# A change to a kernel

A Trainium2 kernel in Tile. Each change is traced through the code before it is run; then its result is given, and at the end why.

## The inputs

From the reference program:

~~~python
D_MODEL = 1024
BATCH = 1
SEQ = 256
DEPTH = 1
N_META = 16
EPS = 1e-6
BLOCK = 128
D_RNN = D_MODEL
RG_BLOCKS = 8
RG_BS = D_RNN // RG_BLOCKS
CONV_W = 4
RG_C = 8.0
MLA_HEADS = 16
Q_LORA = 384
KV_LORA = 256
QK_NOPE = 64
QK_ROPE = 32
V_DIM = 64
ROPE_BASE = 10000.0
PEER_HEADS = 8
PEER_NKEYS = 128
PEER_EXPERTS = PEER_NKEYS * PEER_NKEYS
PEER_QDIM = 256
PEER_TOPK = 16
IN_SIZES = (D_RNN, D_RNN, Q_LORA, KV_LORA, QK_ROPE, D_MODEL, D_MODEL)
IN_SPLITS = tuple(int(s) for s in np.cumsum(IN_SIZES)[:-1])
D_IN = int(sum(IN_SIZES))
DEPTH_2 = 2
N_A_LAYERS = DEPTH_2 // 2
N_B_LAYERS = DEPTH_2 - N_A_LAYERS
D_FF = ((8 * D_MODEL // 3) + 127) // 128 * 128
CONV_WIDTH = 31
HEAD_DIM = 128
N_HEADS = D_MODEL // HEAD_DIM
MOBA_BLOCK = 256
MOBA_TOPK = 3
Q_CHUNK = 32
RMS_EPS = 1e-6
LN_EPS = 1e-5
MACARON_WEIGHT = 0.5
NEG_INF = -1e30
_drawn_inputs = setup_inputs
def setup_inputs(seed=0):
    out = dict(first_inputs(seed))
    for name, value in second_inputs(seed + 1).items():
        if name != "x":
            out[name + "_2"] = value
    return out
def setup_inputs(seed=0):
    import zlib
    import numpy as np
    out = dict(_drawn_inputs(seed))
    spreads = {}
    factors = {'norm1_g': 3.36,
     'rg_ba': 8.0,
     'rg_bx': 6.246,
     'q_norm_g': 6.457,
     'kv_norm_g': 6.664,
     'final_g': 4.05,
     'ffn_norm_post_2': 3.606,
     'mix_norm_pre_2': 3.025,
     'mix_norm_post_2': 2.845,
     'conv_ln_b_2': 2.671,
     'kv_norm_2': 4.657,
     'norm2_g': 5.156,
     'conv_b_in_2': 4.89,
     'conv_b_dw_2': 3.556}
    for name, (base, spread) in spreads.items():
        noise = np.random.default_rng([zlib.crc32(name.encode()), seed]).standard_normal(out[name].shape)
        drawn = base * np.exp(spread * noise) if base else spread * noise
        out[name] = __import__('jax').numpy.asarray(drawn.astype(out[name].dtype))
    for name, factor in factors.items():
        out[name] = (out[name] * factor).astype(out[name].dtype)
    return out
~~~

## The kernel

This version passes the check below. Parts that the changes do not touch are left out, as marked.

~~~python
import math
from contextlib import ExitStack
import numpy as np
import concourse.bass as bass
import concourse.tile as tile
from concourse import mybir
F32 = mybir.dt.float32
F32R = mybir.dt.float32r
BF16 = mybir.dt.bfloat16
I32 = mybir.dt.int32
U32 = mybir.dt.uint32
AF = mybir.ActivationFunctionType
ALU = mybir.AluOpType
AX = mybir.AxisListType
PSUM = bass.MemoryType.PSUM
D = 1024
NM = 16
T = 256
TT = NM + T
NFF = 11
NEG = -1e30
EPS = 1e-6
G_NORM1, G_NORM2, G_FINAL, G_FPRE, G_FPOST, G_MPRE, G_MPOST, G_KV, G_BOUT = 0, 1, 2, 3, 7, 11, 13, 15, 16
P_CW, P_CB, P_BA, P_BX, P_LAM, P_BIN, P_DB, P_LG, P_LB, P_DW = 0, 4, 5, 6, 7, 8, 10, 11, 12, 13
# ... lines 25 to 33 stand in the diff
    nc = tc.nc
    with ExitStack() as ctx:
        try:
            _body(nc, tc, ctx, a, out, dbg)
        except Stop:
            pass
def _body(nc, tc, ctx, a, out, dbg):
    def pool(stack, name, bufs=1, space=None):
        cm = tc.tile_pool(name=name, bufs=bufs) if space is None else tc.tile_pool(name=name, bufs=bufs, space=space)
        p = cm.__enter__()
        stack.callback(cm.__exit__, None, None, None)
        return p
    def dump(name, ap):
        if dbg is not None and name in dbg:
            nc.sync.dma_start(dbg[name], ap)
    def stop(name):
        if dbg is not None and dbg.get("stop") == name:
            raise Stop()
    gp = pool(ctx, "glob")
    pp = pool(ctx, "psum", space=PSUM)
    def ps(tag):
        return pp.tile([128, 512], F32, name=tag, tag=tag, bufs={"pm": 2, "pt": 2, "pa": 4}[tag])
    def load_const(name, shape, src, dt=F32):
# ... lines 57 to 63 stand in the diff
    iota = load_const("iota", [128, 128], a["iota"])
    pv = load_const("pv", [128, NPV, 8], a["pv"])
    mhalf = gp.tile([128, 1], F32, name="mhalf")
    nc.vector.memset(mhalf, -0.5)
    small = pool(ctx, "small")
    class Stream:
        def __init__(self):
            self.pools = [(gp, 2, 3)]
            self.reset()
        def reset(self):
# ... lines 74 to 80 stand in the diff
            p, k = self.rseq[self.ri % len(self.rseq)]
            self.ri += 1
            raw = p.tile([128, 2048], F32, name="raw", tag=f"raw{k}", bufs=self.pools[k][1])
            dst = raw[:, :n]
            if len(src.shape) == 3:
                dst = dst.rearrange("p (c w) -> p c w", c=src.shape[1])
            nc.sync.dma_start(dst, src)
# ... lines 88 to 96 stand in the diff
                nc.vector.tensor_tensor(out=lo, in0=r, in1=hi.bitcast(F32), op=ALU.subtract)
                res.append((hi, lo))
            return res
    st = Stream()
    def cut(pair, c):
        return tuple(v.rearrange("p (c w) -> p c w", c=c) for v in pair)
# ... lines 103 to 107 left out
    def split_to(hi, lo, src):
        nc.scalar.activation(hi, src, AF.Copy)
        nc.vector.tensor_tensor(out=lo, in0=src, in1=hi.bitcast(F32), op=ALU.subtract)
    def rstd(parts, n, wk, rows=128, mul=None, eps=EPS):
        k = len(parts)
        ss = small.tile([128, 2], F32, name="ss", tag="ss", bufs=4)
        for i, p in enumerate(parts):
            sq = wk.tile([128, D], BF16, name="sq", tag="sq", bufs=1)
            nc.scalar.activation(sq[:rows, :p.shape[-1]], p, AF.Square, accum_out=ss[:rows, i:i + 1])
        r = small.tile([128, 1], F32, name="rs", tag="rs", bufs=4)
        if k == 2:
            nc.vector.tensor_tensor(out=r[:rows], in0=ss[:rows, 0:1], in1=ss[:rows, 1:2], op=ALU.add)
            src = r
        else:
            src = ss
        nc.vector.tensor_scalar(r[:rows], src[:rows, 0:1], 1.0 / n, eps, ALU.mult, ALU.add)
        r2 = small.tile([128, 1], F32, name="rr", tag="rr", bufs=6)
        nc.gpsimd.tensor_tensor(out=r2[:rows], in0=r[:rows], in1=mhalf[:rows], op=ALU.pow)
        if mul is not None:
            nc.vector.tensor_scalar(r2[:rows], r2[:rows], mul, None, ALU.mult)
        return r2
    def gain(i, wk, n=D, src=None, bufs=2):
        g = wk.tile([128, n], F32, name="gain", tag=f"gain{n}", bufs=bufs)
        s = a["gains"][i] if src is None else src
        nc.sync.dma_start(g, s.partition_broadcast(128))
        return g
    def transposes(src, nblk, dst_fn, rows=128):
        for b in range(0, nblk, 4):
            n = min(4, nblk - b)
            p = ps("pt")
# ... lines 138 to 145 left out
    def norm_T(src, g, hi, lo, off, wk, rows=128):
        r = rstd([src], D, wk, rows)
        xn = wk.tile([128, D], F32, name="xn", tag="xn", bufs=1)
        nc.vector.scalar_tensor_tensor(out=xn[:rows], in0=src, scalar=r[:rows], in1=g[:rows], op0=ALU.mult, op1=ALU.mult)
        transposes(xn, 8, to_pair(hi, lo, off, rows), rows)
    def gemm_i(srcs, rhs, evac, n, off=0, tag="pa"):
        for r, src in enumerate(srcs):
            p = [ps(tag) for _ in range(2)]
            for u, pair in enumerate(st.units(src)):
                wh, wl = cut(pair, 4)
                for cc in range(4):
                    c = u * 4 + cc
                    for ob in range(2):
                        s = slice(ob * 128, ob * 128 + 128)
                        mm3(p[ob][:, :n], (wh[:, cc, s], wl[:, cc, s]),
# ... lines 161 to 167 stand in the diff
        def go(c, pair, t):
            for half in range(2):
                s = slice(half * 512, half * 512 + 512)
# ... lines 171 to 177 stand in the diff
                    late.append((c, pair))
                else:
                    go(c, pair, 1)
        return acc, lambda: [go(c, pair, 1) for c, pair in late]
    def rows_src(w, n):
        v = w.rearrange("(n c p) d -> n p c d", c=2, p=128)
        return [v[i] for i in range(n)]
    def xt_tile():
        return gp.tile([128, 8, 256], F32R, name="xT", tag="xT", bufs=2)
    with ExitStack() as s1:
        bp = pool(s1, "b1")
        def S(shape, dt=F32, name="S"):
            t = bp.tile([128, 2200], dt, name=name, tag="S", bufs=13)
            n = 1
            for v in shape[1:]:
                n *= v
            v = t[:shape[0], :n]
            if len(shape) == 3:
                v = v.rearrange("p (c w) -> p c w", c=shape[1])
            return v
        def tmp(name, shape, bufs=2, dt=F32):
            return bp.tile(shape, dt, name=name, tag=name, bufs=bufs)
# ... lines 200 to 208 left out
        tiles = ((0, NM), (NM, 128), (NM + 128, 128))
# ... lines 210 to 218 left out
        nc.scalar.activation(az, az, AF.Exp, scale=-1.0)
# ... lines 220 to 253 left out
        def rope_rows(dst1, dst2, x1, x2, ri, n, heads):
            cs = rope[ri][:n, 0:16]
            sn = rope[ri][:n, 16:32]
            t1 = tmp("ropet", [128, 3, 256], 1)
# ... lines 258 to 267 left out
            p = {i: ps("pm" if len(tl) == 2 else "pa") for i in tl}
# ... lines 269 to 281 left out
        def ev_ckv(i, p):
# ... lines 283 to 291 left out
            pt = ps("pt")
# ... lines 293 to 310 left out
                p = ps("pa")
# ... lines 312 to 338 left out
        kT = [S([96, 8, TT], F32, f"kT{i}") for i in range(2)]
# ... lines 340 to 342 left out
            p = ps("pa")
# ... lines 344 to 357 left out
        wv = st.units(a["wkv"])
# ... lines 359 to 361 left out
                p = ps("pa")
# ... lines 363 to 371 left out
            pq = [ps("pm") for _ in range(2)]
# ... lines 373 to 381 left out
        qT = [S([96, 8, T], F32, f"qT{i}") for i in range(2)]
        for t in range(2):
            x1, x2 = qr[t][:, :, 64:80], qr[t][:, :, 80:96]
            rope_rows(x1, x2, x1, x2, t + 1, 128, 16)
            for h in range(0, 16, 4):
                pt = ps("pt")
# ... lines 388 to 394 left out
        gg = S([128, 8, T], F32, "gg")
# ... lines 396 to 399 left out
        for _ in rsteps:
# ... lines 401 to 409 left out
        scale = 96.0 ** -0.5
        orow = S([128, 2, D], F32, "orow")
        for h in range(16):
            if h % 2 == 0:
                k = h // 2
                gemm_i([a["win"][8 + k]], n1, ev_raw(sgr if k < 4 else sga, 2 * (k % 4)), T, NM)
            for t in range(2):
                nk = 144 + 128 * t
                nt = t + 1
                sp = ps("pm")
                nc.tensor.matmul(sp[:, :nk], qT[h // 8][:, h % 8, t * 128:(t + 1) * 128], kT[h // 8][:, h % 8, :nk], start=True, stop=True)
                sc = tmp("sc", [128, TT], 3)
                mxv = small.tile([128, 1], F32, name="mxv", tag="mxv", bufs=4)
                ms = mask[:, 0:144] if t == 0 else mask[:, 144:144 + TT]
# ... lines 424 to 430 stand in the diff
                    nc.tensor.transpose(pt[:, j * 128:(j + 1) * 128], sc[:, NM + j * 128:NM + (j + 1) * 128], ident)
                nc.tensor.transpose(pt[:NM, nt * 128:(nt + 1) * 128], sc[:, 0:NM], ident)
                pT = tmp("pT", [128, 3, 128], 2)
                nc.vector.tensor_copy(pT[:, :nt, :], pt[:, :nt * 128].rearrange("p (j t) -> p j t", j=nt))
                nc.scalar.activation(pT[:NM, 2, :], pt[:NM, nt * 128:(nt + 1) * 128], AF.Copy)
                po = ps("pa")
                hs = slice(h * 64, h * 64 + 64)
                for j in range(nt):
                    nc.tensor.matmul(po[:, :64], pT[:, j, :], vA[:, j, hs], start=j == 0, stop=False)
                nc.tensor.matmul(po[:, :64], pT[:NM, 2, :], vM[:, hs], start=False, stop=True)
                nc.vector.tensor_scalar(orow[:, t, hs], po[:, :64], rsum, None, ALU.mult)
# ... lines 442 to 456 stand in the diff
        oT = (S([128, 8, T], F32R, "oTh"), S([128, 8, T], F32R, "oTl"))
        for t in range(2):
            transposes(orow[:, t, :], 8, to_pair(oT[0], oT[1], t * 128, 128))
        mT = (xt_tile(), xt_tile())
        def ev_att(b, p):
            nc.vector.tensor_tensor(out=sga[:, b, :], in0=p, in1=sga[:, b, :], op=ALU.mult)
# ... lines 463 to 497 stand in the diff
        gemm_i([a["wpq"][i] for i in range(8)], xT, ev_q, T)
        for t in range(2):
            for g4 in range(4):
                p = ps("pm")
# ... lines 502 to 528 stand in the diff
                V.match_replace(wk1, Tv[:, h, k, 0:8], src, -3.4e38)
                yield
# ... lines 531 to 537 stand in the diff
                for i0, ni, nj, o in CAND:
                    d = dst[:, :, o:o + ni * nj].rearrange("p h (i j) -> p h i j", i=ni)
                    V.tensor_tensor(out=d, in0=bc(src[:, :, 0, i0:i0 + ni], nj),
                                    in1=src[:, :, 1, 0:nj].unsqueeze(2).to_broadcast([128, 8, ni, nj]), op=ALU.add)
                yield
            for h in range(8):
                c = cand[:, h, :]
                wk1 = wks[h % 2]
                V.max(tsv[:, h, 0:8], c)
                V.max_index(posu[:, h, 0:8], tsv[:, h, 0:8], c)
                V.match_replace(wk1[:, :NCAND], tsv[:, h, 0:8], c, -3.4e38)
# ... lines 549 to 558 stand in the diff
                V.tensor_tensor(out=eq, in0=eq, in1=cidx[:, h, :].unsqueeze(1).to_broadcast([128, 16, NCAND]), op=ALU.mult)
                V.tensor_reduce(fidx[:, h, :], eq, AX.X, ALU.add)
                yield
            f2 = fidx.rearrange("p h k -> p (h k)")
            V.tensor_copy(sli[:, 0], f2)
            V.tensor_scalar(sli[:, 1], sli[:, 0], 127, None, ALU.bitwise_and)
            V.tensor_scalar(sli[:, 0], sli[:, 0], 7, None, ALU.logical_shift_right)
            V.tensor_scalar(sl[:, 0].rearrange("p h k -> p (h k)"), sli[:, 0], -1.0, None, ALU.mult)
            V.tensor_copy(sl[:, 1].rearrange("p h k -> p (h k)"), sli[:, 1])
            yield
            e = sl[:, 2]
            V.tensor_tensor(out=e, in0=tsv, in1=tsv[:, :, 0:1].to_broadcast([128, 8, 16]), op=ALU.subtract)
            nc.scalar.activation(e, e, AF.Exp)
            sm = small.tile([128, 8], F32, name="sm", tag="sm", bufs=2)
            V.tensor_reduce(sm, e, AX.X, ALU.add)
            V.reciprocal(sm, sm)
            V.tensor_tensor(out=e, in0=e, in1=sm.unsqueeze(2).to_broadcast([128, 8, 16]), op=ALU.mult)
            yield
            p = ps("pt")
            for j in range(3):
# ... lines 579 to 620 stand in the diff
        ch = None
        late = []
        def vgo(ai, pair, cpair, t):
            for half in range(2):
                s = slice(half * 512, half * 512 + 512)
                ts_ = slice(t * 128, t * 128 + 128)
                mm3(acc[t][half], (cpair[0][:, ts_], cpair[1][:, ts_]), (pair[0][:, s], pair[1][:, s]), ai == 0, ai == 127)
        for n in range(64):
            if n % 2 == 0:
                ch = gp.tile([128, 2, 4, T], F32R, name="ch", tag="xT", bufs=2)
                split_to(ch[:, 0], ch[:, 1], C[:, 2 * n:2 * n + 4, :])
            for u, pair in enumerate(st.units(pvv[n])):
# ... lines 633 to 653 stand in the diff
        st.reset()
        def tmp(name, shape, bufs=2, dt=F32):
            return bp.tile(shape, dt, name=name, tag=name, bufs=bufs)
        def t256(name):
            return bp.tile([128, 256], F32, name=name, tag="t256", bufs=7)
        def Q(shape, dt=F32, name="Q"):
            t = bp.tile([128, 2048], dt, name=name, tag="Q", bufs=5)
            n = 1
            for v in shape[1:]:
                n *= v
            v = t[:shape[0], :n]
# ... lines 665 to 676 stand in the diff
                s = slice(half * 512, half * 512 + 512)
# ... lines 678 to 686 stand in the diff
                p = {t: ps("pm") for t in tl}
                for c in range(8):
                    pair = cut(guw[f][c // 2], 2)
                    for t in tl:
                        ts_ = slice(t * 128, t * 128 + 128)
                        mm3(p[t], (xT[0][:, c, ts_], xT[1][:, c, ts_]), (pair[0][:, c % 2, :], pair[1][:, c % 2, :]), c == 0, c == 7)
                for t in tl:
                    sg = t256("sg")
                    h = t256("hh")
# ... lines 696 to 702 left out
            def DN(t, f):
                hp = hT[t, f]
                for b in range(2):
                    pair = dnw[f][b]
# ... lines 707 to 709 left out
            pd = [[ps("pa") for _ in range(2)] for _ in range(2)]
# ... lines 711 to 713 left out
            for f in range(NFF):
                load(f)
                if f < last:
# ... lines 717 to 724 left out
                    dnw[f] = st.units(w[f, 2])
                else:
                    GU((0,), f)
                    DN(0, f - 1)
                    TR(0, f)
# ... lines 730 to 752 stand in the diff
        W30 = T + 30
        ud = tmp("ud", [128, 4, W30], 1)
        uh = Q([128, 4, W30], F32R, "uh")
        ul = Q([128, 4, W30], F32R, "ul")
        nc.vector.memset(ud[:, :, 0:30], 0.0)
        nc.vector.tensor_copy(uh[:, :, 0:30], ud[:, :, 0:30])
# ... lines 759 to 764 stand in the diff
        nc.vector.tensor_copy(dwh, split_w)
# ... lines 766 to 776 stand in the diff
            i = DVC.index(b)
            o = cv[:, b, :]
            nc.vector.tensor_scalar(o, ud[:, i, 0:T], pv[:, P_DW, b:b + 1], pv[:, P_DB, b:b + 1], ALU.mult, ALU.add)
            for k in range(1, 31):
                nc.vector.scalar_tensor_tensor(out=o, in0=ud[:, i, k:k + T], scalar=pv[:, P_DW + k, b:b + 1], in1=o, op0=ALU.mult, op1=ALU.add)
                if k % 8 == 0:
                    yield
            yield
        def ev_cin(b, k, p):
# ... lines 786 to 788 left out
            sg = t256("sg")
            nc.scalar.activation(sg, p, AF.Sigmoid, bias=pv[:, P_BIN + 1, b:b + 1])
            if b in DVC:
                o = ud[:, DVC.index(b), 30:]
            else:
                o = t256("up")
            nc.vector.scalar_tensor_tensor(out=o, in0=ev_cin.a, scalar=pv[:, P_BIN, b:b + 1], in1=sg, op0=ALU.add, op1=ALU.mult)
            if b not in DVC:
                i = PEC.index(b)
                split_to(uh[:, i, 30:], ul[:, i, 30:], o)
        def dv_chain():
# ... lines 800 to 838 stand in the diff
                s = slice(half * 512, half * 512 + 512)
                nc.vector.tensor_tensor(out=yr[:, s], in0=acc[t][half], in1=bout[:, s], op=ALU.add)
            r = rstd([yr], D, bp)
# ... lines 842 to 871 stand in the diff
        orow = Q([128, 2, D], F32, "orow2")
        for h in range(8):
            for t in range(2):
                nk = 128 * (t + 1)
                sp = ps("pm")
                nc.tensor.matmul(sp[:, :nk], qT[:, h, t * 128:(t + 1) * 128], kT[:, h, :nk], start=True, stop=True)
                sc = t256("sc2")
                mxv = small.tile([128, 1], F32, name="mxv", tag="mxv", bufs=4)
                av = al[:, 0:128] if t == 0 else al[:, 128:384]
                nc.vector.scalar_tensor_tensor(out=sc[:, :nk], in0=av, scalar=2.0 ** -(h + 1), in1=sp[:, :nk], op0=ALU.mult, op1=ALU.add)
                nc.vector.tensor_reduce(mxv, sc[:, :nk], AX.X, ALU.max, negate=True)
                rsum = small.tile([128, 1], F32, name="rsum", tag="rsum", bufs=4)
                nc.scalar.activation(sc[:, :nk], sc[:, :nk], AF.Exp, bias=mxv, accum_out=rsum)
                nc.vector.reciprocal(rsum, rsum)
                pt = ps("pt")
                for j in range(t + 1):
                    nc.tensor.transpose(pt[:, j * 128:(j + 1) * 128], sc[:, j * 128:(j + 1) * 128], ident)
                pT = tmp("pT2", [128, 2, 128], 3)
                nc.vector.tensor_copy(pT[:, :t + 1, :], pt[:, :nk].rearrange("p (j t) -> p j t", j=t + 1))
                po = ps("pa")
                hs = slice(h * 128, h * 128 + 128)
# ... lines 893 to 911 stand in the diff
    def cols(w, width=256):
        k, n = w.shape
        return np.ascontiguousarray(w.reshape(k // 128, 128, n // width, width).transpose(2, 1, 0, 3)).reshape(n // width, 128, -1)
    d = {}
    d["x"] = g["x"][0]
# ... lines 917 to 924 left out
    wk = g["w_ukv"][0].reshape(2, 128, 16, 128)
# ... lines 926 to 946 left out
    ffn = np.empty((4, 11, 3, 128, 2048), f32)
# ... lines 948 to 982 left out
~~~

## The check

Each version is built for the chip and then run in the instruction-level simulator with its race detector on. The run must end, and the outputs must be finite and agree with the reference within bounds. A version can fail by a data race, a semaphore race, a deadlock, NaN or inf, wrong values, a read of memory that it has not written, or a refusal by the build. The simulator fills memory that was never written with NaN and refuses most reads of bytes that still belong to an earlier tile. Tile gives a tile its slot at its first write; tiles of one tag take their slots in the order in which the code first writes them, while other ready work may be reordered; a deadlock over slots is found when the kernel is built. The race detector takes semaphore waits and drains, with what follows from them, as order. Queue order serves between TensorE's matmuls and transposes, except in the row-tile case below; on another engine it does not order a compute instruction's write after an earlier compute instruction's read, whatever the distance. It also counts as data races, when nothing orders them, two engines on one PSUM bank and 32-partition quadrant, reads included; two matmuls from different row tiles of one tiling mode into one bank and quadrant; and two Pool instructions in which different Q7 cores both read or both write the same 16 partitions, the cores being counted from each operand's start partition. A wait on an engine's compute instruction covers its earlier compute instructions. Most reads of SBUF or PSUM bytes last written under another tensor's name are refused, padding included.

## Change 1, to the kernel above

~~~diff
--- before.py
+++ after.py
@@ -25,9 +25,10 @@
 NPV = P_DW + 31
 CAND = ((0, 1, 16, 0), (1, 1, 8, 16), (2, 1, 5, 24), (3, 1, 4, 29), (4, 1, 3, 33), (5, 3, 2, 36), (8, 8, 1, 42))
 NCAND = 50
-SPLIT = 64
-HSTEP = 3
-VSTEP = 2
+NACT = 2
+S0A, S0B = 19, 39
+S1A, S1B = 40, 62
+R0STEP, R1STEP = 4, 4
 class Stop(Exception):
     pass
 def body(tc, a, out, dbg=None):
@@ -57,7 +58,11 @@
         t = gp.tile(shape, dt, name=name)
         nc.sync.dma_start(t, src)
         return t
-    X = [gp.tile([128, D], F32, name=f"x{t}") for t in range(2)]
+    def x_tile():
+        return gp.tile([128, D], F32, name="x", tag="x", bufs=2)
+    X = [x_tile() for _ in range(2)]
+    dp = pool(ctx, "dram", space=bass.MemoryType.DRAM)
+    xd = dp.tile([128, 2, D], F32, name="xd")
     for t in range(2):
         nc.sync.dma_start(X[t], a["x"][t * 128:(t + 1) * 128])
     ident = load_const("ident", [128, 128], a["ident"])
@@ -74,7 +79,7 @@
             self.rseq = [(p, k) for k, (p, r, w) in enumerate(self.pools) for _ in range(r)]
             self.wseq = [(p, k) for k, (p, r, w) in enumerate(self.pools) for _ in range(w)]
             self.ri = self.wi = 0
-        def units(self, src, shape=None):
+        def units(self, src, alloc=None):
             n = 1
             for s in src.shape[1:]:
                 n *= s
@@ -88,9 +93,13 @@
             res = []
             h = n // 2
             for u in range(2):
-                p, k = self.wseq[self.wi % len(self.wseq)]
-                self.wi += 1
-                ws = p.tile([128, 2, 1024], F32R, name="ws", tag=f"ws{k}", bufs=self.pools[k][2])
+                if alloc is not None and alloc[1] > 0:
+                    alloc[1] -= 1
+                    ws = alloc[0]()
+                else:
+                    p, k = self.wseq[self.wi % len(self.wseq)]
+                    self.wi += 1
+                    ws = p.tile([128, 2, 1024], F32R, name="ws", tag=f"ws{k}", bufs=self.pools[k][2])
                 hi, lo = ws[:, 0, :h], ws[:, 1, :h]
                 r = raw[:, u * h:(u + 1) * h]
                 nc.scalar.activation(hi, r, AF.Copy)
@@ -161,7 +170,7 @@
                             (rhs[0][:, c, off:off + n], rhs[1][:, c, off:off + n]), c == 0, c == 7)
             for ob in range(2):
                 evac(2 * r + ob, p[ob][:, :n])
-    def gemm_rows(lhs, srcs, tail=2):
+    def gemm_rows(lhs, srcs, tail=2, alloc=None):
         n = 2 * len(srcs)
         acc = [[ps("pa") for _ in range(2)] for _ in range(2)]
         late = []
@@ -171,7 +180,7 @@
                 mm3(acc[t][half], (lhs[0][:, c, t * 128:(t + 1) * 128], lhs[1][:, c, t * 128:(t + 1) * 128]),
                     (pair[0][:, s], pair[1][:, s]), c == 0, c == n - 1)
         for r, src in enumerate(srcs):
-            for u, pair in enumerate(st.units(src)):
+            for u, pair in enumerate(st.units(src, alloc)):
                 c = 2 * r + u
                 go(c, pair, 0)
                 if c >= n - tail:
@@ -424,7 +433,7 @@
                 nc.vector.tensor_tensor_reduce(sc[:, :nk], sp[:, :nk], ms, 1.0, -3e38, ALU.add, ALU.max, mxv)
                 nc.vector.tensor_scalar(mxv, mxv, -scale, None, ALU.mult)
                 rsum = small.tile([128, 1], F32, name="rsum", tag="rsum", bufs=4)
-                nc.scalar.activation(sc[:, :nk], sc[:, :nk], AF.Exp, bias=mxv, scale=scale, accum_out=rsum)
+                last_exp = nc.scalar.activation(sc[:, :nk], sc[:, :nk], AF.Exp, bias=mxv, scale=scale, accum_out=rsum)
                 nc.vector.reciprocal(rsum, rsum)
                 pt = ps("pt")
                 for j in range(nt):
@@ -442,15 +451,19 @@
         if dbg is not None:
             dump("orow", orow)
             stop("orow")
+        def after(i, j):
+            tc.add_manual_dep(i.ins, j.ins.name, mybir.DependencyInfo(mybir.DependencyClass.NoSync, mybir.DependencyReason.DATA), reason="order")
         for b in range(0, 8, 2):
-            nc.scalar.activation(gg[:, b:b + 2, :], gg[:, b:b + 2, :], AF.Gelu_apprx_tanh)
+            i = nc.scalar.activation(gg[:, b:b + 2, :], gg[:, b:b + 2, :], AF.Gelu_apprx_tanh)
+            after(i, last_exp)
         yT = (xt_tile(), xt_tile())
         for b in range(8):
             nc.vector.tensor_tensor(out=gg[:, b, :], in0=gg[:, b, :], in1=hr[:, b, NM:], op=ALU.mult)
             split_to(yT[0][:, b, :], yT[1][:, b, :], gg[:, b, :])
         for v in (sgr, sga):
             for b in range(0, 8, 4):
-                nc.scalar.activation(v[:, b:b + 4, :], v[:, b:b + 4, :], AF.Sigmoid)
+                j = nc.scalar.activation(v[:, b:b + 4, :], v[:, b:b + 4, :], AF.Sigmoid)
+                after(j, i)
         def ev_rnn(b, p):
             nc.vector.tensor_tensor(out=sgr[:, b, :], in0=p, in1=sgr[:, b, :], op=ALU.mult)
         gemm_i([a["wrnn"][i] for i in range(4)], yT, ev_rnn, T)
@@ -463,35 +476,26 @@
             nc.vector.tensor_tensor(out=sga[:, b, :], in0=sga[:, b, :], in1=sgr[:, b, :], op=ALU.add)
             split_to(mT[0][:, b, :], mT[1][:, b, :], sga[:, b, :])
         gemm_i([a["watt"][i] for i in range(4)], oT, ev_att, T)
-        acc, late = gemm_rows(mT, rows_src(a["wout"], 4))
-        def add_acc(t):
+        g2 = gain(G_NORM2, bp, bufs=1)
+        acc, late = gemm_rows(mT, rows_src(a["wout"], 4), 8, [lambda: S([128, 2, 1024], F32R, "wsS"), 5])
+        xT = (xt_tile(), xt_tile())
+        def finish(t):
             for half in range(2):
                 s = slice(half * 512, half * 512 + 512)
                 nc.vector.tensor_tensor(out=X[t][:, s], in0=X[t][:, s], in1=acc[t][half], op=ALU.add)
-        add_acc(0)
+            nc.sync.dma_start(xd[:, t, :], X[t])
+            norm_T(X[t], g2, xT[0], xT[1], t * 128, bp)
+        finish(0)
         late()
-        add_acc(1)
+        finish(1)
         dump("h1", X[0])
         stop("h1")
-        g2 = gain(G_NORM2, bp, bufs=1)
-        xT = (xt_tile(), xt_tile())
-        for t in range(2):
-            norm_T(X[t], g2, xT[0], xT[1], t * 128, bp)
     with ExitStack() as s2:
         cp = pool(s2, "peer")
         C = cp.tile([128, 128, T], F32, name="C")
-        class Arena:
-            def __init__(self, lo, hi):
-                self.v = C[:, lo:hi, :].rearrange("p a t -> p (a t)")
-                self.o = 0
-            def take(self, n):
-                self.o += n
-                assert self.o <= self.v.shape[1]
-                return self.v[:, self.o - n:self.o]
-        qT = C[:, 112:128, :]
-        sc = Arena(96, 112).take(4096).rearrange("p (t s n) -> p t s n", t=2, s=16)
-        ar = Arena(80, 96)
-        keys = ar.take(256).rearrange("p (s n) -> p s n", s=2)
+        qT = C[:, 40:56, :]
+        keys = C[:, 56:58, 0:128]
+        sc = [C[:, 96:112, 128:256], C[:, 80:96, 128:256]]
         nc.sync.dma_start(keys, a["keys"])
         def ev_q(b, p):
             nc.vector.tensor_copy(qT[:, b, :], p)
@@ -502,27 +506,29 @@
                 for j in range(4):
                     s = g4 * 4 + j
                     nc.tensor.matmul(p[:, j * 128:(j + 1) * 128], qT[:, s, t * 128:(t + 1) * 128], keys[:, s % 2, :], start=True, stop=True)
-                nc.scalar.activation(sc[:, t, g4 * 4:(g4 + 1) * 4, :], p.rearrange("p (s n) -> p s n", s=4), AF.Copy)
+                nc.scalar.activation(sc[t][:, g4 * 4:(g4 + 1) * 4, :], p.rearrange("p (s n) -> p s n", s=4), AF.Copy)
         idT = cp.tile([128, 3, T], F32, name="idT")
-        Tv = ar.take(256).rearrange("p (h s k) -> p h s k", h=8, s=2)
-        Iu = ar.take(256).bitcast(U32).rearrange("p (h s k) -> p h s k", h=8, s=2)
-        If = ar.take(256).rearrange("p (h s k) -> p h s k", h=8, s=2)
-        cand = ar.take(8 * NCAND).rearrange("p (h n) -> p h n", h=8)
-        cidx = ar.take(8 * NCAND).rearrange("p (h n) -> p h n", h=8)
-        eqs = [ar.take(16 * NCAND).rearrange("p (k n) -> p k n", k=16) for _ in range(1)]
-        wks = [ar.take(128) for _ in range(2)]
-        tsv = ar.take(128).rearrange("p (h k) -> p h k", h=8)
-        posu = ar.take(128).bitcast(U32).rearrange("p (h k) -> p h k", h=8)
-        posf = ar.take(128).rearrange("p (h k) -> p h k", h=8)
-        sl = ar.take(384).rearrange("p (j h k) -> p j h k", j=3, h=8)
-        sli = ar.take(256).bitcast(I32).rearrange("p (j n) -> p j n", j=2)
+        niota = cp.tile([128, 128], F32, name="niota")
+        nc.vector.tensor_scalar(niota, iota, -1.0, None, ALU.mult)
+        Tv = C[:, 112:120, 192:224].rearrange("p h (s k) -> p h s k", s=2)
+        If = C[:, 120:128, 192:224].rearrange("p h (s k) -> p h s k", s=2)
+        Iu = C[:, 120:128, 192:224].bitcast(U32).rearrange("p h (s k) -> p h s k", s=2)
+        cand = C[:, 96:104, 128:128 + NCAND]
+        cidx = C[:, 104:112, 128:128 + NCAND]
+        eq = C[:, 112:128, 128:128 + NCAND]
+        tsv = C[:, 112:120, 224:240]
+        posu = C[:, 120:128, 224:240].bitcast(U32)
+        posf = C[:, 120:128, 240:256]
+        wks = [cp.tile([128, 128], F32, name=f"wk{i}") for i in range(2)]
+        sl = cp.tile([128, 3, 8, 16], F32, name="sl")
+        sli = cp.tile([128, 2, 128], I32, name="sli")
         def bc(v, k):
             return v.unsqueeze(3).to_broadcast([128, v.shape[1], v.shape[2], k])
         def routing(t):
             V = nc.vector
             for s in range(16):
                 h, k = s // 2, s % 2
-                src = sc[:, t, s, :]
+                src = sc[t][:, s, :]
                 wk1 = wks[s % 2]
                 V.max(Tv[:, h, k, 0:8], src)
                 V.max_index(Iu[:, h, k, 0:8], Tv[:, h, k, 0:8], src)
@@ -531,7 +537,7 @@
                 V.max(Tv[:, h, k, 8:16], wk1)
                 V.max_index(Iu[:, h, k, 8:16], Tv[:, h, k, 8:16], wk1)
                 yield
-            V.tensor_copy(If.rearrange("p h s k -> p (h s k)"), Iu.rearrange("p h s k -> p (h s k)"))
+            V.tensor_copy(If, Iu)
             V.tensor_scalar(If[:, :, 0, :], If[:, :, 0, :], 128.0, None, ALU.mult)
             yield
             for src, dst in ((Tv, cand), (If, cidx)):
@@ -549,10 +555,9 @@
                 V.max(tsv[:, h, 8:16], wk1[:, :NCAND])
                 V.max_index(posu[:, h, 8:16], tsv[:, h, 8:16], wk1[:, :NCAND])
                 yield
-            V.tensor_copy(posf.rearrange("p h k -> p (h k)"), posu.rearrange("p h k -> p (h k)"))
+            V.tensor_copy(posf, posu)
             fidx = sl[:, 0]
             for h in range(8):
-                eq = eqs[0]
                 V.tensor_tensor(out=eq, in0=posf[:, h, :].unsqueeze(2).to_broadcast([128, 16, NCAND]),
                                 in1=iota[:, :NCAND].unsqueeze(1).to_broadcast([128, 16, NCAND]), op=ALU.is_equal)
                 yield
@@ -579,42 +584,59 @@
                 nc.tensor.transpose(p[:, j * 128:(j + 1) * 128], sl[:, j].rearrange("p h k -> p (h k)"), ident)
             nc.scalar.activation(idT[:, :, t * 128:(t + 1) * 128], p[:, :384].rearrange("p (j t) -> p j t", j=3), AF.Copy)
             yield
-        def scatter(lo, hi):
-            w = hi - lo
-            for q in range(64):
-                oh = cp.tile([128, 4, 128 + SPLIT], F32, name="oh", tag="oh", bufs=3)
-                t0 = q * 4
-                nc.vector.tensor_tensor(out=oh[:, :, 0:128], in0=iota.unsqueeze(1).to_broadcast([128, 4, 128]),
-                                        in1=idT[:, 1, t0:t0 + 4].unsqueeze(2).to_broadcast([128, 4, 128]), op=ALU.is_equal)
-                for k in range(4):
-                    t = t0 + k
-                    o = oh[:, k, 128:128 + w]
-                    nc.scalar.activation(o, iota[:, lo:hi], AF.Abs, bias=idT[:, 0, t:t + 1])
+        def scatter(t0, bound):
+            oh = x_tile().rearrange("p (q w) -> p q w", q=4)
+            nc.vector.tensor_tensor(out=oh[:, :, 0:128], in0=iota.unsqueeze(1).to_broadcast([128, 4, 128]),
+                                    in1=idT[:, 1, t0:t0 + 4].unsqueeze(2).to_broadcast([128, 4, 128]), op=ALU.is_equal)
+            for k in range(4):
+                t = t0 + k
+                o = oh[:, k, 128:256]
+                if k < NACT:
+                    nc.scalar.activation(o, iota, AF.Abs, bias=idT[:, 0, t:t + 1])
                     nc.scalar.activation(o, o, AF.Relu, bias=idT[:, 2, t:t + 1], scale=-4.0)
-                p = ps("pm")
-                for k in range(4):
-                    nc.tensor.matmul(p[:, k * w:(k + 1) * w], oh[:, k, 0:128], oh[:, k, 128:128 + w], start=True, stop=True)
-                cs = C[:, lo:hi, t0:t0 + 4]
-                nc.vector.tensor_tensor(out=cs, in0=p[:, :4 * w].rearrange("p (q a) -> p a q", q=4), in1=cs, op=ALU.mult)
-                yield
-        def chain():
-            for t in range(2):
-                yield from routing(t)
-            yield from scatter(0, SPLIT)
-        steps = chain()
-        order = list(range(40)) + list(range(56, 64)) + list(range(48, 56)) + list(range(40, 48))
-        for n in order:
+                else:
+                    nc.vector.tensor_scalar(o, niota, idT[:, 0, t:t + 1], idT[:, 2, t:t + 1], ALU.is_equal, ALU.mult)
+            p = ps("pm")
+            for k in range(4):
+                nc.tensor.matmul(p[:, k * 128:(k + 1) * 128], oh[:, k, 0:128], oh[:, k, 128:256], start=True, stop=True)
+            v = p.rearrange("p (q a) -> p a q", q=4)
+            cs = C[:, 0:bound, t0:t0 + 4]
+            nc.vector.tensor_tensor(out=cs, in0=v[:, 0:bound, :], in1=cs, op=ALU.mult)
+            if bound < 128:
+                nc.scalar.activation(C[:, bound:128, t0:t0 + 4], v[:, bound:128, :], AF.Copy)
+        r0, r1 = routing(0), routing(1)
+        plan = {}
+        for k in range(32):
+            plan.setdefault(S0A + k * (S0B - S0A) // 32, []).append(k * 4)
+            plan.setdefault(S1A + k * (S1B - S1A) // 32, []).append(128 + k * 4)
+        done = 0
+        for n in range(64):
             p = ps("pa")
             for u, pair in enumerate(st.units(a["peer_u"][n])):
                 wh, wl = cut(pair, 8)
                 for c in range(8):
                     mm3(p[:, u * 256:(u + 1) * 256], (wh[:, c, :], wl[:, c, :]), (xT[0][:, c, :], xT[1][:, c, :]), c == 0, c == 7)
-            nc.scalar.activation(C[:, 2 * n:2 * n + 2, :], p.rearrange("p (a t) -> p a t", a=2), AF.Gelu_apprx_tanh)
-            for _ in range(HSTEP):
-                next(steps, None)
-        for _ in steps:
-            pass
-        steps = scatter(SPLIT, 128)
+            v = p.rearrange("p (a t) -> p a t", a=2)
+            cn = C[:, 2 * n:2 * n + 2, :]
+            if done:
+                hb = cp.tile([128, 2, T], F32, name="hb", tag="hb", bufs=2)
+                nc.scalar.activation(hb[:, :, :done], v[:, :, :done], AF.Gelu_apprx_tanh)
+                nc.vector.tensor_tensor(out=cn[:, :, :done], in0=hb[:, :, :done], in1=cn[:, :, :done], op=ALU.mult)
+            if done < T:
+                nc.scalar.activation(cn[:, :, done:], v[:, :, done:], AF.Gelu_apprx_tanh)
+            for _ in range(R0STEP if n < S0A else R1STEP):
+                if next(r0, 0) == 0:
+                    next(r1, 0)
+            if n == S0A - 1:
+                for _ in r0:
+                    pass
+            if n == S1A - 1:
+                for _ in r1:
+                    pass
+            for t0 in plan.get(n, []):
+                scatter(t0, 2 * n + 2)
+                done = t0 + 4
+        assert done == T
         dump("idT", idT)
         acc = [[ps("pa") for _ in range(2)] for _ in range(2)]
         pvv = a["peer_v"].rearrange("(n a j) d -> n j a d", a=2, j=128)
@@ -633,21 +655,40 @@
                 ai = 2 * n + u
                 cpair = (ch[:, 0, ai % 4, :], ch[:, 1, ai % 4, :])
                 vgo(ai, pair, cpair, 0)
-                if ai >= 126:
+                if ai >= 125:
                     late.append((ai, pair, cpair))
                 else:
                     vgo(ai, pair, cpair, 1)
-            for _ in range(VSTEP):
-                next(steps, None)
-            if 2 * n + 4 >= SPLIT:
-                for _ in steps:
-                    pass
-        add_acc(0)
+        def crow(k, n=1):
+            return C[:, 4 * k:4 * (k + n), :].rearrange("p a t -> p (a t)")
+        class Spare:
+            k = 4
+            def tile(self, shape, dt, name, tag, bufs):
+                if name == "sq":
+                    return crow(8)[:, 0:512].bitcast(BF16)
+                self.k += 1
+                return crow(self.k)
+        spare = Spare()
+        hres = crow(0, 2).rearrange("p (t d) -> p t d", t=2)
+        nc.sync.dma_start(hres, xd)
+        gf, gn = crow(2), crow(3)
+        nc.sync.dma_start(gf, a["gains"][G_FINAL].partition_broadcast(128))
+        nc.sync.dma_start(gn, a["gains"][G_FPRE].partition_broadcast(128))
+        X = [x_tile() for _ in range(2)]
+        xT = (xt_tile(), xt_tile())
+        def finish2(t):
+            for half in range(2):
+                s = slice(half * 512, half * 512 + 512)
+                nc.vector.tensor_tensor(out=X[t][:, s], in0=hres[:, t, s], in1=acc[t][half], op=ALU.add)
+            r = rstd([X[t]], D, spare)
+            nc.vector.scalar_tensor_tensor(out=X[t], in0=X[t], scalar=r, in1=gf, op0=ALU.mult, op1=ALU.mult)
+            norm_T(X[t], gn, xT[0], xT[1], t * 128, spare)
+        finish2(0)
         for v in late:
             vgo(*v, 1)
-        add_acc(1)
-    dump("peer", X[0])
-    stop("peer")
+        finish2(1)
+    dump("b1", X[0])
+    stop("b1")
     with ExitStack() as s3:
         bp = pool(s3, "b2")
         st.pools.append((bp, 1, 5))
@@ -665,12 +706,6 @@
             if len(shape) == 3:
                 v = v.rearrange("p (c w) -> p c w", c=shape[1])
             return v
-        gf = gain(G_FINAL, bp)
-        for t in range(2):
-            r = rstd([X[t]], D, bp)
-            nc.vector.scalar_tensor_tensor(out=X[t], in0=X[t], scalar=r, in1=gf, op0=ALU.mult, op1=ALU.mult)
-        dump("b1", X[0])
-        stop("b1")
         def post(t, acc, g, mul):
             r = rstd(acc, D, bp, mul=mul)
             for half in range(2):
@@ -678,9 +713,17 @@
                 y = tmp("y", [128, 512])
                 nc.vector.scalar_tensor_tensor(out=y, in0=acc[half], scalar=r, in1=g[:, s], op0=ALU.mult, op1=ALU.mult)
                 nc.vector.tensor_tensor(out=X[t][:, s], in0=X[t][:, s], in1=y, op=ALU.add)
-        def ffn(i, xT, gpre):
+        class Pre:
+            def __init__(self, items):
+                self.g = [gain(gi, bp, bufs=3) for gi, _ in items]
+                self.xT = [(alloc(), alloc()) for _, alloc in items]
+            def __call__(self, t):
+                for g, x in zip(self.g, self.xT):
+                    norm_T(X[t], g, x[0], x[1], t * 128, bp)
+        def ffn(i, xT, nxt):
             w = a["ffn"][i]
-            gpost = gain(G_FPOST + i, bp)
+            gpost = gain(G_FPOST + i, bp, bufs=3)
+            nx = nxt()
             guw, dnw, hh, hT = {}, {}, {}, {}
             pd = None
             def GU(tl, f):
@@ -730,23 +773,19 @@
                     dnw[f] = st.units(w[f, 2])
                     DN(0, f)
                     post(0, pd[0], gpost, 0.5)
+                    nx(0)
                     GU((1,), f)
                     DN(1, f - 1)
                     TR(1, f)
                     DN(1, f)
             post(1, pd[1], gpost, 0.5)
-        def pre(gi, alloc):
-            g = gain(gi, bp)
-            xT = (alloc(), alloc())
-            for t in range(2):
-                norm_T(X[t], g, xT[0], xT[1], t * 128, bp)
-            return xT
+            nx(1)
+            return nx.xT
         def q_tile():
             return Q([128, 8, 256], F32R, "xT2")
-        ffn(0, pre(G_FPRE + 0, xt_tile), None)
+        xT, = ffn(0, xT, lambda: Pre([(G_MPRE + 0, q_tile)]))
         dump("f0", X[0])
         stop("f0")
-        xT = pre(G_MPRE + 0, q_tile)
         cv = Q([128, 8, T], F32, "cv")
         PEC = (1, 3, 5, 7)
         DVC = (0, 2, 4, 6)
@@ -759,6 +798,8 @@
         nc.vector.tensor_copy(ul[:, :, 0:30], ud[:, :, 0:30])
         ones = tmp("ones", [128, 128], 1)
         nc.vector.memset(ones, 1.0 / D)
+        ones1 = tmp("ones1", [128, 128], 1)
+        nc.vector.memset(ones1, 1.0 / 128)
         dwh = tmp("dwh", [128, 31, 8], 1, F32R)
         dwl = tmp("dwl", [128, 31, 8], 1)
         split_w = pv[:, P_DW:P_DW + 31, :]
@@ -766,11 +807,11 @@
         nc.vector.tensor_tensor(out=dwl, in0=split_w, in1=dwh.bitcast(F32), op=ALU.subtract)
         def dwconv_pe(b):
             i = PEC.index(b)
-            p = ps("pt")
+            p = ps("pm")
             for k in range(31):
-                dg = tmp("diag", [128, 2, 128], 6, F32R)
+                dg = tmp("diag", [128, 2, 128], 4, F32R)
                 nc.scalar.activation(dg[:, 0, :], ident, AF.Copy, scale=dwh[:, k, b:b + 1].bitcast(F32))
-                nc.scalar.activation(dg[:, 1, :], ident, AF.Copy, scale=dwl[:, k, b:b + 1])
+                nc.vector.tensor_scalar(dg[:, 1, :], ident, dwl[:, k, b:b + 1], None, ALU.mult)
                 mm3(p[:, :T], (dg[:, 0, :], dg[:, 1, :]), (uh[:, i, k:k + T], ul[:, i, k:k + T]), k == 0, k == 30)
             nc.scalar.activation(cv[:, b, :], p[:, :T], AF.Identity, bias=pv[:, P_DB, b:b + 1])
         def dwconv_v(b):
@@ -800,39 +841,52 @@
             for b in DVC:
                 yield from dwconv_v(b)
         dsteps = dv_chain()
+        yT = (xt_tile(), xt_tile())
+        gpost = gain(G_MPOST + 0, bp, bufs=3)
+        bout = gain(G_BOUT, bp, bufs=3)
+        nx = Pre([(G_FPRE + 1, q_tile)])
+        st1 = []
+        def stats(b, sh):
+            if not st1:
+                p = ps("pm")
+                nc.tensor.matmul(p[:, :T], ones1, cv[:, b, :], start=True, stop=True)
+                nc.scalar.activation(sh, p[:, :T], AF.Copy)
+                st1.extend([tps("pt"), tps("pt")])
+            nc.vector.tensor_tensor(out=cv[:, b, :], in0=cv[:, b, :], in1=sh, op=ALU.subtract)
+            sq = t256("sqc")
+            nc.scalar.activation(sq, cv[:, b, :], AF.Square)
+            for p, v in zip(st1, (cv[:, b, :], sq)):
+                nc.tensor.matmul(p[:, :T], ones, v, start=stats.n == 0, stop=stats.n == 7)
+            stats.n += 1
+        stats.n = 0
+        tps = ps
+        shift = tmp("shift", [128, T], 1)
         for b in range(8):
             gemm_i([a["wcin"][b]], xT, lambda k, p, b=b: ev_cin(b, k, p), T)
             for _ in range(2):
                 next(dsteps, None)
-        for b in PEC:
-            dwconv_pe(b)
+            if b >= 4:
+                dwconv_pe(PEC[b - 4])
         for _ in dsteps:
             pass
         dump("cv", cv)
-        pmu = ps("pt")
-        for b in range(8):
-            nc.tensor.matmul(pmu[:, :T], ones, cv[:, b, :], start=b == 0, stop=b == 7)
-        mu = t256("mu")
-        nc.scalar.activation(mu, pmu[:, :T], AF.Copy)
-        pvr = ps("pt")
-        for b in range(8):
-            nc.vector.tensor_tensor(out=cv[:, b, :], in0=cv[:, b, :], in1=mu, op=ALU.subtract)
-            sq = t256("sqc")
-            nc.scalar.activation(sq, cv[:, b, :], AF.Square)
-            nc.tensor.matmul(pvr[:, :T], ones, sq, start=b == 0, stop=b == 7)
-        rs = t256("rs_")
+        for b in (0, 2, 1, 3, 4, 5, 7, 6):
+            stats(b, shift)
+        mz, rs, t1 = t256("mz"), t256("rs_"), t256("t1")
         eps5 = tmp("eps5", [128, 1], 1)
         nc.vector.memset(eps5, 1e-5)
-        nc.scalar.activation(rs, pvr[:, :T], AF.Sqrt, bias=eps5)
+        nc.vector.tensor_copy(mz, st1[0][:, :T])
+        nc.vector.tensor_tensor(out=t1, in0=mz, in1=mz, op=ALU.mult)
+        nc.vector.tensor_tensor(out=t1, in0=st1[1][:, :T], in1=t1, op=ALU.subtract)
+        nc.vector.tensor_scalar(t1, t1, 0.0, None, ALU.max)
+        nc.scalar.activation(rs, t1, AF.Sqrt, bias=eps5)
         nc.vector.reciprocal(rs, rs)
-        yT = (xt_tile(), xt_tile())
         for b in range(8):
+            nc.vector.tensor_tensor(out=cv[:, b, :], in0=cv[:, b, :], in1=mz, op=ALU.subtract)
             nc.vector.tensor_tensor(out=cv[:, b, :], in0=cv[:, b, :], in1=rs, op=ALU.mult)
             nc.scalar.activation(cv[:, b, :], cv[:, b, :], AF.Silu, bias=pv[:, P_LB, b:b + 1], scale=pv[:, P_LG, b:b + 1])
             split_to(yT[0][:, b, :], yT[1][:, b, :], cv[:, b, :])
-        acc, late = gemm_rows(yT, rows_src(a["wcout"], 4), 4)
-        gpost = gain(G_MPOST + 0, bp)
-        bout = gain(G_BOUT, bp)
+        acc, late = gemm_rows(yT, rows_src(a["wcout"], 4), 8)
         def post_c(t):
             yr = tmp("xn", [128, D], 1)
             for half in range(2):
@@ -842,30 +896,33 @@
             nc.vector.scalar_tensor_tensor(out=yr, in0=yr, scalar=r, in1=gpost, op0=ALU.mult, op1=ALU.mult)
             nc.vector.tensor_tensor(out=X[t], in0=X[t], in1=yr, op=ALU.add)
         post_c(0)
+        nx(0)
         late()
         post_c(1)
+        nx(1)
+        xT, = nx.xT
         dump("conv", X[0])
         stop("conv")
-        ffn(1, pre(G_FPRE + 1, q_tile), None)
-        ffn(2, pre(G_FPRE + 2, xt_tile), None)
+        xT, = ffn(1, xT, lambda: Pre([(G_FPRE + 2, xt_tile)]))
+        xkv, xq = ffn(2, xT, lambda: Pre([(G_KV, q_tile), (G_MPRE + 1, q_tile)]))
         dump("f2", X[0])
         stop("f2")
-        xkv = pre(G_KV, q_tile)
-        kT = Q([128, 8, T], F32, "kT2")
+        def G8(n):
+            return gp.tile([128, 2048], F32, name="g8", tag="xT", bufs=2).rearrange("p (c w) -> p c w", c=n)
+        kT = G8(8)
         qT = Q([128, 8, T], F32, "qT2")
-        vr = Q([128, 2, D], F32, "vr")
+        vr = G8(2)
         def ev_copy(dst, scale):
             def fn(b, p):
                 nc.scalar.activation(dst[:, b, :], p, AF.Copy, scale=scale)
             return fn
-        acc, late = gemm_rows(xkv, rows_src(a["wv"], 4), 4)
+        acc, late = gemm_rows(xkv, rows_src(a["wv"], 4), 8)
         for t in range(2):
             for half in range(2):
                 nc.scalar.activation(vr[:, t, half * 512:half * 512 + 512], acc[t][half], AF.Copy)
             if t == 0:
                 late()
         gemm_i([a["wk"][i] for i in range(4)], xkv, ev_copy(kT, 1.0), T)
-        xq = pre(G_MPRE + 1, xt_tile)
         gemm_i([a["wq"][i] for i in range(4)], xq, ev_copy(qT, 128.0 ** -0.5), T)
         al = tmp("alibi", [128, 384], 1)
         nc.sync.dma_start(al, a["alibi"])
@@ -893,19 +950,25 @@
                 for j in range(t + 1):
                     nc.tensor.matmul(po[:, :128], pT[:, j, :], vr[:, j, hs], start=j == 0, stop=j == t)
                 nc.scalar.activation(orow[:, t, hs], po[:, :128], AF.Copy, scale=rsum)
-        oT = (xt_tile(), xt_tile())
+        oT = (q_tile(), q_tile())
         for t in range(2):
             transposes(orow[:, t, :], 8, to_pair(oT[0], oT[1], t * 128, 128))
-        acc, late = gemm_rows(oT, rows_src(a["wo"], 4), 4)
-        gpost = gain(G_MPOST + 1, bp)
+        acc, late = gemm_rows(oT, rows_src(a["wo"], 4), 8)
+        gpost = gain(G_MPOST + 1, bp, bufs=3)
+        nx = Pre([(G_FPRE + 3, q_tile)])
         post(0, acc[0], gpost, None)
+        nx(0)
         late()
         post(1, acc[1], gpost, None)
+        nx(1)
+        xT, = nx.xT
         dump("attn", X[0])
         stop("attn")
-        ffn(3, pre(G_FPRE + 3, q_tile), None)
-        for t in range(2):
-            nc.sync.dma_start(out[t * 128:(t + 1) * 128], X[t])
+        class NoPre:
+            xT = None
+            def __call__(self, t):
+                nc.sync.dma_start(out[t * 128:(t + 1) * 128], X[t])
+        ffn(3, xT, NoPre)
 def pack(i):
     g = {k: np.asarray(v) for k, v in i.items()}
     f32 = np.float32
~~~

### Trace

1. Hunks in order.
   - Constants: a scatter schedule replaces SPLIT and the step counts.
   - X gets tag "x", bufs=2, and a DRAM tile `xd` is added.
   - `units` and `gemm_rows` take `alloc`, so hi/lo slices may lie in S slots.
   - `after` adds ordering edges on ScalarE.
   - wout: tail 8, and norm2 moves into `finish`.
   - PEER: scratch is rearranged within C, with wks, sl and sli now in tiles of their own; scatter is interleaved with the U loop, through tags "x", "pm" and the new "hb".
   - V loop: late from 125; residual and two norms go through `crow` views.
   - ffn: `Pre` objects, gains with bufs=3.
   - Conv: dwconv_pe on "pm", shifted variance.
   - Attention: kT and vr on gp tag "xT", oT on Q; output store in `NoPre`.

2. wout. `gemm_rows(mT, rows_src(a["wout"], 4), 8, [lambda: S(...), 5])` has n = 8, so `c >= n - tail` is `c >= 0` and every unit is held for t=1. Eight pairs stay live. The first five come from S (2048 of 2200 elements). The other three come from wseq, where gp alone has 3 ws slots. The S slots needed are freed by attention work that precedes wout, and sga and sgr end with ev_att. Eight held, eight available.

3. Does `finish(0)` deadlock on tag "xT"? mT fills both slots, and late() still reads it. `norm_T` for t=0 makes two "pt" tiles, and "pt" has two. Its transposes can run; its evacuations wait for mT, hence for late's matmuls. Those need acc[1], held weights and mT, and none of these depends on the evacuations. finish(1) wants "pt" later. The chain has no loop.

4. X and xd. finish writes `xd[:, t, :]` after both halves were added, and the tile is tracked by Tile. The two X slots are released after the store and norm_T, then the 64 `oh` tiles rotate through them ([128,4,256] = 1024 floats, matching D).

5. Scratch in C. qT has rows 40:56; keys rows 56:58; sc[0] rows 96:112 and sc[1] rows 80:96, columns 128:256; Tv rows 112:120 and Iu/If rows 120:128, columns 192:224; tsv/posu columns 224:240; posf 240:256; eq columns 128:178; cand and cidx over sc[0]'s rows. Score writes touch neither qT nor keys. Is cand written before sc[0] is used up? It follows all 16 max steps of routing(0), and routing(1) reads sc[1], rows 80:96. `V.tensor_copy(If, Iu)` converts in place on identical addresses, element for element, so the 2-port half-split warning about shifted overlaps does not bite.

6. U loop against scratch. n=0: gelu to C[0:2], done=0. n=19: t0=0, bound 40; C[40:128, 0:4] is written, over qT and keys, whose reads were issued before the loop; live scratch starts at column 128. n=20: U writes C[40:42]. First half: 19+31*20//32 = 38, so done=128 then. At n=40, U writes C[80:82,128:256], over sc[1]. r0 is drained at n=18. r1 is stepped four per trip from n=19 at the latest and drained at n=39 (`n == S1A - 1`), so every scratch read precedes. Second half: 40+31*22//32 = 61, done=256, and the assertion holds.

7. Is each element multiplied exactly once? The scatter at n multiplies rows 0:2n+2 and copies weights to the rest. Trip n+1 puts gelu into hb for `:done` and multiplies by those weights; `done:` goes straight to C. Several t0 in one trip share the bound, and done ends at the largest. Each cell gets both factors once. The equality branch compares niota with the negated index; -0.0 equals 0. Relu gives w at distance 0 and, w being at most 1, zero elsewhere.

8. In scatter, VectorE reads `v[:, 0:bound]` and ScalarE `v[:, bound:128]` from one PSUM bank. The Trainium skill's PSUM page says two engines reading one bank and quadrant collide. Both accesses go through one tile p, and Tile serializes same-bank pairs of two engines within a tensor. No Pool access touches PSUM.

9. V loop tail. Late holds 125, 126, 127: three ws slots in gp, exactly three. At n=63 the two new pairs need two slots while 125 holds one; 124 is released. All three use the last `ch` (124..127). finish2(0) writes xT, whose second slot waits for that ch, hence for late; its two "pt" tiles let the transposes pass first. Same shape as step 3, and it ends the same way.

10. `crow`: hres rows 0:8, gf 8:12, gn 12:16, xn rows 20:24 then 24:28, sq rows 32:34. Every C row was read by split_to earlier. `Spare.tile` accepts the calls in rstd and norm_T by position and keyword. sq's bitcast should turn 512 floats into 1024 bf16; earlier uses kept the element size, so this rests on the view scaling its last dim. hres reloads h1, and X is wholly written before rstd.

11. Gains, bufs=3. Conv holds gpost, bout and FPRE+1. ffn(2) holds gpost, KV and MPRE+1. Each new one replaces a gain whose last use is earlier in the code, so the sync queue cannot wait on something behind it.

12. Q, five slots. Conv: MPRE pair, cv, uh, ul = 5; the FPRE+1 pair is first written after wcin and dwconv freed slots. ffn(2) ends with KV and MPRE+1 pairs, 4. Attention: qT fifth, orow after xkv ends, oT after xq, next pair after qT and orow. The xT tag carries yT, then ffn(2)'s input, then vr and kT, each after its predecessor's last read. b2's gp 3 + 5 ws slots hold eight late pairs.

13. Conv. dwconv_pe(PEC[b-4]) at b=4..7 takes blocks 1,3,5,7; block 7 was evacuated just above. "pm" is otherwise unused there. Variance: shift is block 0's mean (ones1 = 1/128); all blocks subtract it; ones gives m and E[x²], and var = E[x²]-m², clamped. The later `subtract mz` and rs normalize correctly. st1 takes two "pt" banks, with one start each. VectorE takes one PSUM input per instruction.

14. Space. PEER: formerly idT 3072 + oh 9216 = 12288; now 3072+512+1024+1536+1024+4096 = 11264. b2 grows by 4096+512+1024-2048 = 3584 bytes; the visible tags plus gp come to roughly 200 KiB of about 208, with ffn's own tiles left out, so that total cannot be formed.

15. Manual edges: Gelu after the last Exp, Sigmoid after Gelu, all on ScalarE with no data path back, so no cycle.

16. Weighing: no fault was found. The leftovers are b2's space and the size-changing bitcast. The riskiest new access is the U write over sc[1] at n=40, closed by `if n == S1A - 1:` draining r1, with Tile tracking C. Forecast: this should pass.

Verdict before the run: it passes the check (chance of passing: 79 in 100).

### Result

The version passed the check.

## Why change 1 passed

A near version deadlocked:

~~~text
DeadlockException: Deadlock detected!
Tile kT2_17292 (needed by I-17489, InstActivation from kernel.py::915) is waiting for a slot of tag 'Q' of pool 'b2' (bufs=5); all of that tag's slots are held by vr_17294, xT2_15838, xT2_15839, xT2_15840, xT2_15841.
Tile ws_17798 (needed by I-17799, InstActivation from kernel.py::105) is waiting for a slot of tag 'ws1' of pool 'b2' (bufs=5); all of that tag's slots are held by ws_17558, ws_17615, ws_17618, ws_17675, ws_17678.
Tile raw_18260 (needed by I-18261, InstDMACopy from kernel.py::92) is waiting for a slot of tag 'raw1' of pool 'b2' (bufs=1); all of that tag's slots are held by raw_17853.
[cut]
~~~

From that version to this one:

~~~diff
--- before.py
+++ after.py
@@ -908,7 +908,9 @@
         dump("f2", X[0])
         stop("f2")
-        kT = Q([128, 8, T], F32, "kT2")
+        def G8(n):
+            return gp.tile([128, 2048], F32, name="g8", tag="xT", bufs=2).rearrange("p (c w) -> p c w", c=n)
+        kT = G8(8)
         qT = Q([128, 8, T], F32, "qT2")
-        vr = Q([128, 2, D], F32, "vr")
+        vr = G8(2)
         def ev_copy(dst, scale):
             def fn(b, p):
@@ -949,5 +951,5 @@
                     nc.tensor.matmul(po[:, :128], pT[:, j, :], vr[:, j, hs], start=j == 0, stop=j == t)
                 nc.scalar.activation(orow[:, t, hs], po[:, :128], AF.Copy, scale=rsum)
-        oT = (xt_tile(), xt_tile())
+        oT = (q_tile(), q_tile())
         for t in range(2):
             transposes(orow[:, t, :], 8, to_pair(oT[0], oT[1], t * 128, 128))
~~~

The place that could most easily have broken is the first write of `kT`. After `ffn(2, ...)`, the `G_KV` and `G_MPRE + 1` pairs from `q_tile` hold four of the five slots of tag "Q".

In the near version `vr` took the fifth. The message says so: `kT2_17292` waits while `vr_17294` and `xT2_15838` to `xT2_15841` hold everything.

From the code, the waiting is likely circular. The `wk` gemm runs four sources and takes two "pa" tiles each; "pa" has four. Its third source therefore needs the first evacuated, and `ev_copy(kT, 1.0)` evacuates into the tile that has no slot. `xkv` is released only after the fourth source has read it, and `xq` is read only after that. The "ws1" and "raw1" lines of the message are likely work stuck behind this.

`G8` puts `vr` and `kT` under tag "xT" of `gp`. Its two slots held the input of `ffn(2, ...)`, whose last reads come before either tile's first write. "Q" then has the two pairs plus `qT`: exactly five.

The rule comes from the message and the check's text: Tile grants a slot at first write, and a tile whose holders wait on it deadlocks during the build.

On a chip. No chip run of this version is shown, and a pass in the simulator leaves that open.

The trace in hindsight. The forecast was right. Step 12 decided it: four "Q" slots held by the two pairs, `qT` the fifth, `vr` and `kT` on "xT" after `ffn(2)`'s input. It did not spell out that `ev_copy(kT, 1.0)` runs while `xkv` is still being read, and step 16 ranked another access as riskiest.

Recounted and right: 38 and 61 in step 6, rows 20:24 and 24:28 in step 10, 11264 and 3584 in step 14.

The pass settles two open doubts for the checker: the space in "b2", whose total was not formed, and the `bitcast(BF16)` view. Step 2's freed S slots rest partly on left-out lines.

To carry over. When a change keeps input tiles alive longer, count the slots of their tag at the first write of each output evacuated while those inputs are still being read. Where those remaining reads themselves wait for that evacuation, as the `wk` gemm's do through the four "pa" tiles, the output needs a slot that no unfinished reader of the same gemm is holding.
